# A change to a kernel

A Trainium2 kernel in raw Bass. Each change is traced through the code before it is run; then its result is given, and at the end why.

## The inputs

From the reference program:

~~~python
D_MODEL = 1024
BATCH = 1
SEQ = 1024
DEPTH = 1
D_MIX = 2 * D_MODEL
D_CONV = D_MIX // 2
D_LRU = D_MIX - D_CONV
CONV_GROUPS = 8
LRU_HEADS = 8
LRU_HEAD_DIM = D_LRU // LRU_HEADS
CONV_KERNEL = 31
SHORT_CONV = 4
LRU_C = 8.0
D_IN = 3 * D_CONV + 2 * D_LRU
EPS = 1e-6
GRID_W = 64
CTX_LEN = 256
N_MIXERS = 2
M_HEADS = 4
M_DV = D_MODEL // M_HEADS
M_DK = M_DV // 2
M_CHUNK = 128
M_PROJ = 2 * M_HEADS * M_DK + 2 * M_HEADS * M_DV + 4 * M_HEADS
F_GROUPS = 8
F_GROUP_DIM = D_MODEL // F_GROUPS
FFN_DIM = 2816
CONV_W = 3
_drawn_inputs = setup_inputs
def setup_inputs(seed=0):
    out = dict(first_inputs(seed))
    for name, value in second_inputs(seed + 1).items():
        if name != "x":
            out[name + "_2"] = value
    return out
def setup_inputs(seed=0):
    import zlib
    import numpy as np
    out = dict(_drawn_inputs(seed))
    spreads = {}
    factors = {'dw_b': 3.961,
     'cln_b': 6.651,
     'pw2_b': 3.675,
     'br': 8.0,
     'bi': 5.924,
     'ffn_conv_b_2': 7.823}
    for name, (base, spread) in spreads.items():
        noise = np.random.default_rng([zlib.crc32(name.encode()), seed]).standard_normal(out[name].shape)
        drawn = base * np.exp(spread * noise) if base else spread * noise
        out[name] = __import__('jax').numpy.asarray(drawn.astype(out[name].dtype))
    for name, factor in factors.items():
        out[name] = (out[name] * factor).astype(out[name].dtype)
    return out
~~~

## The kernel

This version passes the check below. Parts that the changes do not touch are left out, as marked.

~~~python
from contextlib import ExitStack
import concourse.bass as bass
from concourse import mybir
F32 = mybir.dt.float32
F32R = mybir.dt.float32r
ALU = mybir.AluOpType
ACT = mybir.ActivationFunctionType
ds = bass.ds
P = 128
EPS = 1e-6
BIG = 1e30
GRID = 64
def block_pair_kernel(nc, A, out):
    x, ctx = A["x"][0], A["ctx_2"][0]
    SEQ, D = x.shape
    CTX = ctx.shape[0]
    KD = D // P
    NT = SEQ // P
# ... lines 19 to 22 left out
    KF = FFN // P
    HEADS, DK, DV = 4, P, D // 4
# ... lines 25 to 31 left out
    VW = DV + 1
# ... lines 33 to 73 left out
    with ExitStack() as ctxs:
# ... lines 75 to 80 left out
        def share(total, *events):
            at_count = 0
            for name, n in events:
                shared[name] = (total, at_count)
                at_count += n
        share("x_high", ("xh_L1", KD), ("xh_G1", KD), ("xh_G2", KD), ("xh_G3", KD), ("xh_c", KD), ("xh_Gx", KD), ("xh_r", NT), ("xh_G6", KD), ("xh_G7", KF))
        share("x_low", ("xl_L1", KD), ("xl_G1", KD), ("xl_G2", KD), ("xl_G3", KD), ("xl_c", KD), ("xl_Gx", KD), ("xl_r", NT), ("xl_G6", KD), ("xl_G7", KF))
        share("dve_stage", *((n, 1) for n in ("stage_zero", "pv", "diag", "ctxn", "pj", "mod_ok", "sc_ok", "var_ok", "n1_ms", "lf_sb", "rows_sb", "rec_zero", "n2_done")))
        share("pe_stage", *((n, 1) for n in ("stage_ps", "r_ps", "ctxT_ps", "mean_ps", "var_ps", "stat1_ps", "stat1_ps2", "stat2_ps", "stat3_ps", "stat4_ps")))
        share("act_stage", *((n, 1) for n in ("rms", "lam_e", "ln_sd", "n1_sd2", "n1_sd1", "f_e", "n2_sd", "n3_sd", "n4_sd")))
        for a, b, n in (("xsh", "w_ok", KD), ("xsl", "va_ok", KD), ("i_ok", "kw_ok", KD), ("r_ok", "t_ps", KD), ("th_ok", "e_ok", KD),
# ... lines 92 to 98 stand in the diff
                sems[name] = sem(name)
            return sems[name]
        BEGIN_AT_ONE = ("ada_used", "ada_summed", "cs_free0", "cs_free1", "res_free0", "res_free1", "msum_ok", "xs_ok",
                        "ri_ps", "lru_out", "lru_y", "vpad_ok", "cs_out", "proj_out0", "proj_out1", "h_out0", "h_out1",
                        "ffn_conv", "ffn_silu", "act_sb",
                        "cs_sb", "ada_sb", "p_ok", "num_free", "yT_free0", "yT_free1", "low_sb0", "low_sb1", "act_out", "bx", "h_sb0", "h_sb1")
        def at(name, n):
            return ev(name), n + (1 if name in BEGIN_AT_ONE else shared.get(name, (name, 0))[1])
        XH = sb("XH", [P, KD, SEQ], F32R)
        XL = sb("XL", [P, KD, SEQ], F32R)
# ... lines 109 to 113 left out
        B1 = sb("B1", [P, KD, SEQ])
        B2 = sb("B2", [P, KD, SEQ])
        VP = SEQ + 32
        LP = SEQ + 4
        SCR = sb("SCR", [P, VP + LP + 5 * SEQ])
# ... lines 119 to 122 left out
        avg = sb("avg", [P, P])
# ... lines 124 to 127 left out
        SC = sb("SC", [P, 9, KD])
# ... lines 129 to 137 left out
        PS = [ctxs.enter_context(nc.psum_tensor(f"PS{b}", [P, SEQ], F32)) for b in range(4)]
        vpad = SCR[:, 0:VP]
        lxpad = SCR[:, VP:VP + LP]
        T = [SCR[:, 0:SEQ], SCR[:, VP:VP + SEQ]] + [SCR[:, VP + LP + SEQ * n:VP + LP + SEQ * (n + 1)] for n in range(5)]
# ... lines 142 to 151 left out
        PIECE = 4 * P
        PIECES = 3 * D // PIECE
        mod_in = [B1[:, 4 * h:4 * h + 4, :].rearrange("p a (b n) -> p (a b) n", n=PIECE) for h in range(2)]
        MOD_PS = PS[2][:, SEQ // 2:SEQ // 2 + 3 * KD]
# ... lines 156 to 187 left out
        NCOL = 3 * 2 * HEADS
        COLS = b1[:, end:end + NCH * NCOL].rearrange("p (c n) -> p c n", n=NCOL)
        ECOL = b2[:, end:end + NCH * 4 * HEADS].rearrange("p (c n) -> p c n", n=4 * HEADS)
        ROWS = b2[0:NCOL, n_loaded + HQ:n_loaded + HQ + ALL]
# ... lines 192 to 197 left out
        taken = [sem("psum_taken0"), sem("psum_taken1")]
# ... lines 199 to 208 left out
        G2, G3 = Product(KD), Product(KD)
# ... lines 210 to 213 left out
        G5 = Product(KD)
        G6 = Product(2 * KF)
        down = [(k, min(KD, KF - k)) for k in range(0, KF, KD)]
        G7 = [Product(KD) for _ in down]
# ... lines 218 to 233 left out
            def link(self, ins):
                self.sig(ins)
                self.wait()
        def bc(a, n):
            return a.rearrange("p (h o) -> p h o", o=1).to_broadcast([a.shape[0], a.shape[1], n])
        def recurrence(eng, prepare, heads, step=None, steps=0):
# ... lines 240 to 262 left out
        def _(sp):
# ... lines 264 to 275 left out
            for q in range(PIECES):
# ... lines 277 to 279 left out
                if q == 1:
                    sp.wait_ge(*at("xT_sb", NT))
                    sp.dma_start(xT_d.rearrange("(k p) t -> p k t", p=P), B2[:]).then_inc(ev("xT_out"), 16)
# ... lines 283 to 292 left out
            def ada_load(j, half):
                sp.wait_ge(*at("ada_summed", 2 * j + half))
                sp.dma_start(b2[:, 0:3 * D].rearrange("p (k n) -> p k n", k=KD),
                             ada_w.rearrange("(k p) n -> p k n", p=P)[:, :, ds(6 * P * j + 3 * P * half, 3 * P)]).then_inc(ev("ada_in"), 16)
# ... lines 297 to 301 left out
            def l1_loads(j, stores):
# ... lines 303 to 306 left out
                else:
                    sp.wait_ge(*at("ctxT_sb", 1))
                    sp.dma_start(ctxT_d.rearrange("(k p) t -> p k t", p=P),
                                 SCR[:, VP:VP + 2 * SEQ].rearrange("p (k t) -> p k t", k=KD)).then_inc(ev("ctxT_out"), 16)
# ... lines 311 to 336 left out
            with sp.Fori(0, KD // 2) as i:
# ... lines 338 to 340 left out
            for s in range(2):
                unit(G3.U + s, s, cols_of(w_out, 0, KD, s * P))
# ... lines 343 to 349 left out
            with sp.Fori(0, KD // 2 - 1) as i:
                for s in range(2):
                    unit(G3.U + 2 + 2 * i + s, s, cols_of(w_out, 0, KD, 2 * P * i + (2 + s) * P))
                    sp.wait_ge(*at(f"res_free{s}", i + 1))
                    sp.dma_start(T[s], xT_d[ds(2 * P * i + (2 + s) * P, P), :]).then_inc(ev(f"res_in{s}"), 16)
            def proj_unit(t, s):
                unit(GxG.U + t, (GxG.U + s) % 2, cols_of(m_in_w, 0, KD, MP - P if isinstance(t, int) and t == 0 else t * P + -P))
            def proj_store(t, s, ctx=False):
                sp.wait_ge(*at("proj_sb", t + 1))
                c0 = 0 if ctx else CTX
# ... lines 360 to 366 stand in the diff
            proj_store(0, 0, True)
            W = ALL // 16
            sp.wait_ge(*at("proj_out0", 16))
# ... lines 370 to 376 stand in the diff
            proj_store(1, 1)
            for t in range(4, 6):
                proj_unit(t, t % 2)
# ... lines 380 to 385 left out
            for t in range(6, Q_TILES + 3):
                proj_unit(t, t % 2)
                proj_store(t - 2, t % 2)
            first = Q_TILES + 1
            with sp.Fori(0, KV_TILES // 2) as i:
                for u in range(2):
                    s = (first + u) % 2
                    proj_unit(2 * i + (first + u + 2), s)
                    proj_store(2 * i + (first + u), s, True)
            first += KV_TILES
            with sp.Fori(0, KD // 2 - 1) as i:
                for u in range(2):
                    s = (first + u) % 2
                    proj_unit(2 * i + (first + u + 2), s)
# ... lines 400 to 490 left out
        def _(pool):
            step = Chain(pool, "pool_step")
            tt = nc.gpsimd.tensor_tensor
            def low(U, slot, kc=KD):
                pool.wait_ge(hi_done, U + 1)
                tt(wl[slot][:, 0:kc, :], raw[slot][:, 0:kc, :], wh[slot][:, 0:kc, :].bitcast(F32), ALU.subtract).then_inc(lo_done, 1)
            pool.sem_inc(lo_done, 2)
            nc.gpsimd.memset(ident[:], 0.0).then_inc(step.sem, 1)
            nc.gpsimd.memset(avg[:], 1.0 / D).then_inc(step.sem, 1)
# ... lines 500 to 515 left out
            nc.gpsimd.memset(msum_t, 0.0).then_inc(ev("msum_zero"), 1)
            nc.gpsimd.memset(vpad[:, 0:TAPS - 1], 0.0).then_inc(ev("pads_zero"), 1)
            nc.gpsimd.memset(lxpad[:, 0:SHORT - 1], 0.0).then_inc(ev("pads_zero"), 1)
            def conv_sum(j):
                pool.wait_ge(*at("conv_ok", j + 1))
                pool.wait_ge(*at("msum_ok", j))
                pool.wait_ge(*at("msum_zero", 1))
                tt(msum_t, msum_t, B1[:, ds(j, 1), :].rearrange("p a t -> p (a t)"), ALU.add).then_inc(ev("msum_ok"), 1)
            def l1_pool(j, summed):
# ... lines 525 to 537 left out
                low(U + 6, 0)
# ... lines 539 to 543 left out
                pool.wait_ge(*at("pads_zero", 2))
                tt(vpad[:, TAPS - 1:TAPS - 1 + SEQ], vc_t, sg_t, ALU.mult).then_inc(ev("vpad_ok"), 1)
            l1_pool(0, False)
            with pool.Fori(1, KD) as j:
                l1_pool(j, True)
            low(G1a.U + 1, (G1a.U + 1) % 2)
# ... lines 550 to 552 left out
            def low_tiles(g, n=None):
                n = n or g.n
                if n >= 2:
                    with pool.Fori(0, n // 2) as i:
                        for s in range(2):
                            low(g.U + 1 + 2 * i + s, (g.U + 1 + s) % 2)
                if n % 2:
                    low(g.U + n, (g.U + n) % 2)
            low(G1a.U + 2, (G1a.U + 2) % 2)
            conv_sum(KD - 1)
            for i in range(2, 4):
                low(G1a.U + 1 + i, (G1a.U + 1 + i) % 2)
            low_tiles(G1b)
            low_tiles(G2)
# ... lines 567 to 579 stand in the diff
                m = M[d]["slots"][slot]
                pool.wait_ge(*at("w_ok", 2 * j + (2 * NC + d + 1)))
                pool.wait_ge(*at("dc_ps", HEADS * 2 * j + HEADS * (2 * NC + d - 1)))
                tt(M[d]["q2"], m["q"], m["U"], ALU.mult).then_inc(ev("q2_ok"), 1)
            with pool.Fori(0, NT // 2) as i:
# ... lines 585 to 590 left out
                tt(o, o, bc(pvec("m_norm_g_2", KD), P), ALU.mult).then_inc(ev("gate_ok"), 1)
            def read_low(c, s):
                pool.wait_ge(*at("xh_r", c + 1))
                tt(XL[:, :, ds(P * c, P)], T[2 + s].rearrange("p (k t) -> p k t", k=KD),
# ... lines 595 to 600 stand in the diff
                for s in range(2):
                    read_low(2 * i + s, s)
                    gate(i + 1, s)
            read_low(NT - 2, 0)
            read_low(NT - 1, 1)
# ... lines 606 to 618 stand in the diff
                if not last:
                    low_tiles(G7[g])
# ... lines 621 to 627 stand in the diff
                        tt(T[0], T[0], T[3], ALU.add).then_inc(ev("zssq_ok"), 1)
        @block.scalar
        def _(act):
            step = Chain(act, "act_step")
# ... lines 632 to 642 left out
            def tiles(g, evac, opened=True, kc=KD, kc_next=KD):
                def pair(i, first, kcs):
                    for s in range(2):
                        if not first:
                            high_at(g.U + 1 + s, i, kcs[s])
                        elif s == 0:
                            high_at(g.U + 2, i, kcs[s])
                        if evac:
                            act.wait_ge(unit_used, 2 * i + (g.U + s + 3))
                            evac(2 * i + s, PS[(g.T + s) % 2], taken[(g.T + s) % 2])
                pair(0, opened, (kc, kc))
                if g.n // 2 > 2:
                    with act.Fori(1, g.n // 2 - 1) as i:
                        pair(i, False, (kc, kc))
                pair(g.n // 2 - 1, False, (kc, kc_next))
            for c in range(NT // 2):
                act.dma_start(B1[:, 2 * c:2 * c + 2, :], x[2 * P * c:2 * P * (c + 1), :].rearrange("(c p) d -> p c d", p=P)).then_inc(ev(f"x_in{c}"), 16)
# ... lines 660 to 682 left out
            def l1_act(j, opened=False):
# ... lines 684 to 695 left out
                f(lxpad[:, SHORT - 1:SHORT - 1 + SEQ], PS[0][:], ACT.Copy).then_inc(ev("lx_sb"), 1)
                act.wait_ge(*at("lx_sb", j + 1))
                act.sem_inc(taken[0], 1)
# ... lines 699 to 707 left out
                act.sem_inc(taken[1], 1)
# ... lines 709 to 716 left out
                f(sg_t, PS[0][:], ACT.Sigmoid).then_inc(taken[0], 1)
# ... lines 718 to 728 left out
                act.sem_inc(taken[1], 1)
# ... lines 730 to 752 left out
            for g, k0 in ((G1a, 0), (G1b, KD // 2)):
                tiles(g, lambda t, ps, tk: f(B2[:, ds(t + k0, 1), :].rearrange("p a t -> p (a t)"), ps[:], ACT.Copy).then_inc(tk, 1), g is G1a)
            second(G2)
            act.wait_ge(*at("var_ps", 1))
# ... lines 757 to 769 left out
            for k in range(KD):
                act.wait_ge(*at("yconv_ok", KD))
                act.wait_ge(unit_used, G2.end)
                f(XH[:, k, :], B1[:, k, :], ACT.Copy).then_inc(ev("xh_G3"), 1)
# ... lines 774 to 788 left out
            for k in range(KD):
                f(XCH[:, k, :], cn[:, k, :], ACT.Identity, scale=SC[:, 4, k:k + 1], bias=ADA[:, k, 1:2]).then_inc(ev("xh_c"), 1)
# ... lines 791 to 795 left out
            act.wait_ge(*at("stat1_ps", 1))
# ... lines 797 to 800 left out
            def proj(t, s, bias, ctx=False, fn=ACT.Identity):
# ... lines 802 to 809 left out
                act.sem_inc(taken[b], 1)
# ... lines 811 to 877 left out
            with act.Fori(0, NT // 2 - 1) as i:
# ... lines 879 to 885 left out
            def y_tiles(i, opened=False):
                if opened:
                    high_at(G5.U + 2, i)
                for s in range(2):
                    if not opened:
                        high_at(G5.U + 1 + s, i)
                    t = 2 * i + s
                    b = (G5.T + s) % 2
                    act.wait_ge(unit_used, 2 * i + (G5.U + s + 3))
                    f(B1[:, ds(t, 1), :].rearrange("p a t -> p (a t)"), PS[b][:], ACT.Copy).then_inc(ev("y_sb"), 1)
# ... lines 896 to 899 left out
                    act.sem_inc(taken[b], 1)
            y_tiles(0, True)
            with act.Fori(1, KD // 2) as i:
                y_tiles(i)
            second(G6)
            act.wait_ge(*at("stat2_ps", 1))
# ... lines 906 to 917 stand in the diff
                act.wait_ge(*at("h2_t", k + 1))
                if k == 0:
                    act.wait_ge(unit_used, G5.end)
                f(XH[:, k, :], T[2 + k % 2], ACT.Identity, bias=ADA[:, 3 * KD + k, 0:1]).then_inc(ev("xh_G6"), 1)
            def ffn_tile(j, opened=False, kc_next=KD):
                high_at(G6.U + 2 if opened else G6.U + 1, j)
# ... lines 924 to 930 left out
                act.sem_inc(taken[b], 1)
                if not opened:
# ... lines 933 to 937 left out
            with act.Fori(1, KF) as j:
                ffn_tile(j)
            n = 0
            for g, (k0, kc) in enumerate(down):
                second(G7[g], kc)
                for k in range(kc):
                    act.wait_ge(*at(f"act_in{n % 2}", 16 * (n // 2 + 1)))
                    if k == 0:
                        act.wait_ge(unit_used, (G6 if g == 0 else G7[g - 1]).end)
# ... lines 947 to 950 left out
                else:
                    for t in range(KD):
# ... lines 953 to 958 left out
                        f(T[3], B1[:, t, :], ACT.Square).then_inc(ev("zsq_ok"), 1)
            act.wait_ge(*at("stat4_ps", 1))
# ... lines 961 to 967 left out
        def _(pe):
            mm = nc.tensor.matmul
            def product(ps, w, kc, X, n, first=0):
# ... lines 971 to 973 left out
                for k in range(kc):
                    for W, Y in ((wh[w], XHt), (wl[w], XHt), (wh[w], XLt)):
                        for c in range(0, n, step_n):
                            last = mm(ps[:, c:c + step_n], W[:, k, :], Y[:, k, c:c + step_n], start=(seen == 0), stop=(seen == total - 1))
                        seen += 1
                return last
            def tile(U, slot, ps, tk, nth, kc=KD, X=(XH, XL), n=SEQ):
                pe.wait_ge(lo_done, U + 3)
                pe.wait_ge(tk, nth + 1)
                product(ps, slot, kc, X, n).then_inc(unit_used, 1)
            def opening(g, ready, kc=KD, before=0):
                pe.wait_ge(lo_done, g.U + 4)
                for s in range(2):
                    pe.wait_ge(taken[(g.T + s) % 2], (g.T + s) // 2 + 1)
                for k in range(kc):
                    pe.wait_ge(*at(ready, before + k + 1))
                    for s in range(2):
                        w, ps = (g.U + s) % 2, PS[(g.T + s) % 2]
                        for n, (W, Y) in enumerate(((wh[w], XH), (wl[w], XH), (wh[w], XL))):
                            for c in range(0, SEQ, 512):
                                last = mm(ps[:, c:c + 512], W[:, k, :], Y[:, k, c:c + 512], start=(k == 0 and n == 0), stop=(k == kc - 1 and n == 2))
                        if k == kc - 1:
                            last.then_inc(unit_used, 1)
# ... lines 997 to 1001 left out
            def stat(ps, src, event):
                for c in range(2):
                    last = mm(ps[:, 512 * c:512 * c + 512], avg[:], src[:, 512 * c:512 * c + 512], start=True, stop=True)
                last.then_inc(ev(event), 1)
            pe.sem_inc(unit_used, 2)
            pe.sem_inc(taken[0], 1)
            pe.sem_inc(taken[1], 1)
            pe.wait_ge(*at("consts", 3))
            for c in range(NT):
# ... lines 1011 to 1014 left out
                for k in range(KD):
                    last = nc.tensor.transpose(PS[c % 2][:, k * P:(k + 1) * P], B1[:, c, k * P:(k + 1) * P], ident[:])
                last.then_inc(ev("xT_ps"), 1)
            pe.wait_ge(*at("stage_in", 16 * len(stage_rows)))
            for t in range(NST):
                last = nc.tensor.transpose(PS[2][:, t * P:(t + 1) * P], SCR[:, t * P:(t + 1) * P], ident[:])
            last.then_inc(ev("stage_ps"), 1)
            pe.wait_ge(*at("diag", 1))
            for c in range(2):
                last = mm(PS[3][:, 512 * c:512 * c + 512], avg[:], T[3][:, 512 * c:512 * c + 512], start=True, stop=True)
            last.then_inc(ev("r_ps"), 1)
            pe.wait_ge(*at("ctxn", 1))
            pe.wait_ge(*at("xT_sb", NT))
            for c in range(NC):
                for k in range(KD):
                    last = nc.tensor.transpose(PS[c][:, k * P:(k + 1) * P], ctx_t[:, c, k * P:(k + 1) * P], ident[:])
            last.then_inc(ev("ctxT_ps"), 1)
            pe.wait_ge(*at("pv", 1))
            for q in range(PIECES):
                pe.wait_ge(*at("mod_sum", q + 1))
                for c in range(4):
                    last = mm(MOD_PS[:, 4 * q + c:4 * q + c + 1], T[4][:, PIECE * (q % 2) + c * P:PIECE * (q % 2) + (c + 1) * P], ones[:], start=True, stop=True)
                last.then_inc(ev("mod_sum_used"), 1)
            def ada(j, half):
                pe.wait_ge(*at("ada_summed", 2 * j + (half + 1)))
                for c in range(3):
                    for v in range(2):
                        last = mm(PS[3][:, 512 * half + 2 * c + v:512 * half + 2 * c + v + 1], ada_acc[:, v, c * P:(c + 1) * P], ones[:], start=True, stop=True)
                last.then_inc(ev("ada_used"), 1)
            def l1_pe(j, opened=False):
# ... lines 1045 to 1052 stand in the diff
                pe.wait_ge(*at("ada_sb", j))
                for c, ps in enumerate((PS[2], PS[3])):
                    for n, (W, Y) in enumerate(((wh[0], xsH), (wl[0], xsH), (wh[0], xsL))):
                        for h in range(0, SEQ, 512):
                            last = mm(ps[:, h:h + 512], W[:, c, :], Y[:, h:h + 512], start=(n == 0), stop=(n == 2))
                last.then_inc(unit_used, 1)
                pe.wait_ge(unit_used, U + 5)
                pe.sem_inc(ev("ri_ps"), 1)
                tile(U + 3, 1, PS[0], taken[0], 2 * j + 1)
                pe.wait_ge(*at("i_ok", j + 1))
                ada(j, 0)
                tile(U + 4, 0, PS[1], taken[1], 2 * j + 1)
                pe.wait_ge(lo_done, U + 5 + 3)
                pe.wait_ge(*at("r_ok", j + 1))
                product(PS[2], 1, KD, (XH, XL), SEQ).then_inc(unit_used, 1)
# ... lines 1068 to 1071 left out
            with pe.Fori(1, KD) as j:
# ... lines 1073 to 1078 left out
            stat(PS[2], msum_t, "mean_ps")
# ... lines 1080 to 1100 left out
            def proj_pairs(first, n, ctx):
                with pe.Fori(0, n // 2) as i:
                    for u in range(2):
                        t = first + u
                        b, w = (GxG.T + t) % 2, (GxG.U + t) % 2
                        if ctx:
                            pe.wait_ge(lo_done, 2 * i + (GxG.U + t + 3))
                            pe.wait_ge(taken[b], i + ((GxG.T + t) // 2 + 1))
# ... lines 1109 to 1113 left out
            DEN = PS[0][:, SEQ - HEADS:SEQ]
            pe.wait_ge(taken[0], (G5.T + 1) // 2 + 1)
            pe.wait_ge(taken[1], G5.T // 2 + 1)
            pe.wait_ge(*at("gate_rows_in", 16))
            for c in range(NCH):
                last = nc.tensor.transpose(PS[1][:, NCOL * c:NCOL * (c + 1)], ROWS[:, P * c:P * (c + 1)], ident[0:NCOL, 0:NCOL])
            last.then_inc(ev("cols_ps"), 1)
            def transposes(k, slot, d, seq):
# ... lines 1122 to 1130 left out
                for h in range(D // P):
                    last = nc.tensor.transpose(PS[1][:, h * P:(h + 1) * P], m["v"][:, h, :], ident[:])
                last.then_inc(ev("t_ps"), 1)
                if seq:
                    if not (isinstance(y, int) and y == 0):
                        pe.wait_ge(*at("p_ok", y))
                    for h in range(HEADS):
                        last = mm(PS[2][:, h * P:(h + 1) * P], m["k"][:, h, :], m["q"][:, h, :], start=True, stop=True)
                    last.then_inc(ev("s_ps"), 1)
            def heads(k, slot, d, seq):
# ... lines 1141 to 1144 left out
                if seq:
# ... lines 1146 to 1148 left out
                    for h in range(HEADS):
                        mm(DEN[:, h:h + 1], m["p"][:, h, :], m["va"][:, h, DV:VW], start=True, stop=False)
                        last = mm(DEN[:, h:h + 1], m["q2"][:, h, :], m["C"][:, h, DV:VW], start=False, stop=True)
                    last.then_inc(ev("den_ps"), 1)
                    pe.wait_ge(*at("num_free", HEADS * y))
                for h in range(HEADS):
                    if seq:
                        num = PS[3][:, DV * h:DV * (h + 1)]
                        mm(num, m["p"][:, h, :], m["va"][:, h, 0:DV], start=True, stop=False)
                        mm(num, m["q2"][:, h, :], m["C"][:, h, 0:DV], start=False, stop=True).then_inc(ev("num_ps"), 1)
                    if h >= 2:
                        pe.wait_ge(*at("c_ok", HEADS * x + (h - 1)))
                    elif not seq:
                        pe.wait_ge(*at("c_ok", HEADS * x))
                    elif h == 1:
                        pe.wait_ge(*at("rec_ok", y + 1))
                    mm(DC[h % 2], m["kw"][:, h, :], m["va"][:, h, :], start=True, stop=True).then_inc(ev("dc_ps"), 1)
# ... lines 1166 to 1168 left out
            with pe.Fori(0, NT // 2) as i:
                for s in range(2):
                    c = 2 * i + s
                    pe.wait_ge(*at("hn_ok", c + 1))
                    pe.wait_ge(*at(f"yT_free{s}", i))
                    for k in range(KD):
                        last = nc.tensor.transpose(PS[s][:, k * P:(k + 1) * P],
                                                   HN[s][:, k * P:(k + 1) * P], ident[:])
                    last.then_inc(ev("hT_ps"), 1)
            half = SEQ // 2
            pe.wait_ge(lo_done, G5.U + 4)
            for c in range(2):
                pe.wait_ge(*at("xl_r", (c + 1) * NT // 2))
                for s in range(2):
                    if c == 0:
                        pe.wait_ge(*at(f"yT_free{s}", NT // 2))
                    w, ps = (G5.U + s) % 2, PS[(G5.T + s) % 2]
                    for k in range(KD):
                        for n, (W, Y) in enumerate(((wh[w], XH), (wl[w], XH), (wh[w], XL))):
                            last = mm(ps[:, half * c:half * (c + 1)], W[:, k, :], Y[:, k, half * c:half * (c + 1)],
                                      start=(k == 0 and n == 0), stop=(k == KD - 1 and n == 2))
                    if c == 1:
                        last.then_inc(unit_used, 1)
# ... lines 1192 to 1199 stand in the diff
                opening(G7[g], "xl_G7", kc, k0)
# ... lines 1201 to 1208 stand in the diff
                    last = nc.tensor.transpose(PS[t % 2][:, k * P:(k + 1) * P], B1[:, k, t * P:(t + 1) * P], ident[:])
                last.then_inc(ev("out_ps"), 1)
        @block.vector
        def _(dve):
            step = Chain(dve, "dve_step")
            V = nc.vector
            def log1p(e, s, z, p):
                step.link(V.tensor_scalar(s, e, 2.0, None, ALU.add))
                step.link(V.reciprocal(s, s))
# ... lines 1218 to 1226 left out
            for c in range(NT):
                dve.wait_ge(*at("xT_ps", c + 1))
                V.tensor_copy(B2[:, :, c * P:(c + 1) * P], PS[c % 2][:].rearrange("p (k t) -> p k t", k=KD)).then_inc(ev("xT_sb"), 1)
            dve.wait_ge(*at("stage_ps", 1))
# ... lines 1231 to 1233 left out
            step.link(V.reciprocal(small[:, 2, 0:NT + NC], small[:, 1, 0:NT + NC]))
# ... lines 1235 to 1252 left out
            dve.wait_ge(*at("ctxT_ps", 1))
# ... lines 1254 to 1283 left out
            dve.wait_ge(*at("r_ps", 1))
# ... lines 1285 to 1288 left out
            for k in range(KD):
                if k >= 2:
                    dve.wait_ge(*at("xl_L1", k - 1))
                V.scalar_tensor_tensor(out=T[5 + k % 2], in0=B2[:, k, :], scalar=SC[:, 0, k:k + 1], in1=PS[3][:], op0=ALU.mult, op1=ALU.mult).then_inc(ev("h_t"), 1)
# ... lines 1293 to 1295 left out
            def short_conv(j):
                step.link(V.tensor_copy(PJd[:, TAPS:NJ], PJ[:, ds(j, 1), TAPS:NJ].rearrange("p a n -> p (a n)")))
                dve.wait_ge(*at("lx_sb", j + 1))
                dve.wait_ge(*at("pads_zero", 2))
                dve.wait_ge(*at("bx", j))
                step.link(V.tensor_scalar(xs_t, lxpad[:, 0:SEQ], PJd[:, TAPS + 1:TAPS + 2], PJd[:, TAPS + SHORT + 1:TAPS + SHORT + 2],
                                          ALU.mult, ALU.add))
                for t in range(1, SHORT):
                    ins = V.scalar_tensor_tensor(out=xs_t, in0=lxpad[:, t:t + SEQ], scalar=PJd[:, TAPS + 1 + t:TAPS + 2 + t],
                                                 in1=xs_t, op0=ALU.mult, op1=ALU.add)
                    if t < SHORT - 1:
                        step.link(ins)
                ins.then_inc(ev("xs_ok"), 1)
# ... lines 1309 to 1324 left out
            def ada_sum(j, half, both):
                dve.wait_ge(*at("ada_in", 32 * j + 16 * (half + 1)))
                dve.wait_ge(*at("ada_used", 2 * j + half))
# ... lines 1328 to 1335 left out
            def ada_copy(j):
                dve.wait_ge(*at("ada_used", 2 * j + 2))
                for half in range(2):
                    ins = V.tensor_copy(ADA[:, ds(6 * j + 3 * half, 3), :], PS[3][:, 512 * half:512 * half + 6].rearrange("p (c t) -> p c t", t=2))
                ins.then_inc(ev("ada_sb"), 1)
            short_conv(0)
            ada_sum(0, 0, True)
            lru(0)
            for first, end, both in ((1, CTX_STEPS + 1, True), (CTX_STEPS + 1, KD, False)):
                n = 1 + (SHORT - 1) + 1 + (TAPS - 1) + 1 + 2 * (KD * (2 if both else 1) - 1)
                with dve.Fori(first, end) as j:
# ... lines 1347 to 1354 stand in the diff
                step.base += first * n
                step.done(end - first)
            ada_sum(KD - 1, 1, False)
# ... lines 1358 to 1362 left out
            stt = V.scalar_tensor_tensor
            step.link(stt(out=SC[:, 4, :], in0=ADA[:, KD:2 * KD, 1], scalar=1.0, in1=pvec("pre_mix_g_2", KD), op0=ALU.add, op1=ALU.mult))
            step.link(stt(out=SC[:, 5, :], in0=ADA[:, KD:2 * KD, 0], scalar=1.0, in1=pvec("pre_mix_g_2", KD), op0=ALU.add, op1=ALU.mult))
            step.link(V.tensor_tensor(SC[:, 5, :], SC[:, 5, :], pvec("final_g", KD), ALU.mult))
            step.link(V.tensor_tensor(SC[:, 6, :], ADA[:, 2 * KD:3 * KD, 0], pvec("post_mix_g_2", KD), ALU.mult))
            step.link(stt(out=SC[:, 7, :], in0=ADA[:, 4 * KD:5 * KD, 0], scalar=1.0, in1=pvec("pre_ffn_g_2", KD), op0=ALU.add, op1=ALU.mult))
            step.link(V.tensor_tensor(SC[:, 8, :], ADA[:, 5 * KD:6 * KD, 0], pvec("post_ffn_g_2", KD), ALU.mult))
            dve.sem_inc(ev("sc_ok"), 1)
            conv(KD - 1)
            dve.wait_ge(*at("mean_ps", 1))
            dve.wait_ge(*at("msum_ok", KD))
            for k in range(KD):
                step.link(V.tensor_tensor(B1[:, k, :], B1[:, k, :], PS[2][:], ALU.subtract))
                if k == 0:
                    step.link(V.tensor_tensor(T[5], B1[:, 0, :], B1[:, 0, :], ALU.mult))
                else:
                    step.link(V.tensor_tensor(T[4], B1[:, k, :], B1[:, k, :], ALU.mult))
# ... lines 1380 to 1386 left out
            for k in range(KD):
                V.tensor_tensor(B1[:, k, :], B1[:, k, :], T[6], ALU.mult).then_inc(ev("ln_t"), 1)
# ... lines 1389 to 1418 left out
            for k in range(KD):
                dve.wait_ge(*at("xh_G3", k + 1))
                V.tensor_tensor(XL[:, k, :], B1[:, k, :], XH[:, k, :].bitcast(F32), ALU.subtract).then_inc(ev("xl_G3"), 1)
            def g3(t, s, i, ps, tk):
# ... lines 1423 to 1426 left out
                stt(out=row, in0=T[2], scalar=SC[:, 1, :][:, ds(t, 1)], in1=T[s], op0=ALU.mult, op1=ALU.add).then_inc(ev("x1_ok"), 1)
# ... lines 1428 to 1438 left out
            dve.wait_ge(*at("stat1_ps", 1))
            step.link(V.tensor_scalar(T[1], PS[2][:], EPS, EPS, ALU.add, ALU.mult))
            dve.wait_ge(*at("stat1_ps2", 1))
# ... lines 1442 to 1445 left out
            def x_low(k):
                dve.wait_ge(*at("xh_Gx", k + 1))
                stt(out=XL[:, k, :], in0=T[4 + k % 2], scalar=ADA[:, k, 0:1], in1=XH[:, k, :].bitcast(F32), op0=ALU.add, op1=ALU.subtract).then_inc(ev("xl_Gx"), 1)
            for k in range(KD):
                if k >= 2:
                    dve.wait_ge(*at("xl_Gx", k - 1))
                stt(out=T[4 + k % 2], in0=B2[:, k, :], scalar=SC[:, 5, k:k + 1], in1=T[1], op0=ALU.mult, op1=ALU.mult).then_inc(ev("x2n"), 1)
# ... lines 1453 to 1458 left out
            for k in range(KD):
                stt(out=B2[:, k, :], in0=B2[:, k, :], scalar=pcol("final_g", k), in1=T[0], op0=ALU.mult, op1=ALU.mult).then_inc(ev("x2_sb"), 1)
# ... lines 1461 to 1463 left out
            stt(out=LS[:, 0, :], in0=LS[:, 0, :], scalar=0.0, in1=LS[:, 4, :], op0=ALU.min, op1=ALU.subtract).then_inc(ev("lf_sb"), 1)
# ... lines 1465 to 1501 left out
            DEN = PS[0][:, SEQ - HEADS:SEQ]
            def col(cols, q, n, d):
                return cols[:, ds(chunk_of(n, d), 1), (2 * q + d) * HEADS:(2 * q + d + 1) * HEADS].rearrange("p a h -> p (a h)")
            def weigh(k, slot, d, seq):
                m, w = M[d]["slots"][slot], M[d]
                n, x, j, y = indices(k, slot, d)
                if seq:
                    dve.wait_ge(*at(f"chunk_in{d}{slot}", 32 * k + 32))
                    step.link(V.tensor_tensor(m["M"], m["M"], bc(col(COLS, 0, n, d), P), ALU.subtract))
                    stt(out=m["M"], in0=m["M"], scalar=0.0, in1=mask[d][:].rearrange("p (o t) -> p o t", o=1).to_broadcast([P, HEADS, P]), op0=ALU.max, op1=ALU.add).then_inc(ev("d_ok"), 1)
# ... lines 1512 to 1517 left out
            def heads(k, slot, d, seq):
                n, x, j, y = indices(k, slot, d)
                if seq:
# ... lines 1521 to 1525 left out
                    V.reciprocal(r, r).then_inc(ev("rec_ok"), 1)
                last = P - 1 if d == 0 else 0
                dve.wait_ge(*at("w_ok", x + 1))
                for h in range(HEADS):
                    dve.wait_ge(*at("dc_ps", HEADS * x + (h + 1)))
                    C = M[d]["C"][:, h, :]
# ... lines 1532 to 1536 left out
            def read_sum(c, s, i):
                dve.wait_ge(*at(f"h_in{s}", 32 * i + 32))
                row = B1[:, ds(c, 1), :]
                V.tensor_tensor(row, row, B2[:, ds(c, 1), :], ALU.add).then_inc(ev("hs_ok"), 1)
            def read_norm(c, s, i):
                dve.wait_ge(*at("hrms", c + 1))
                step.link(V.reciprocal(small[:, 5, 0:HEADS], small[:, 4, 0:HEADS]))
# ... lines 1544 to 1546 left out
                V.tensor_tensor(HN[s].rearrange("p (h e) -> p h e", h=HEADS), B1[:, ds(c, 1), :].rearrange("p a (h e) -> p (a h) e", h=HEADS),
                                bc(small[:, 5, 0:HEADS], DV), ALU.mult).then_inc(ev("hn_ok"), 1)
            def read_gate(c, s, i):
# ... lines 1550 to 1552 left out
                V.tensor_tensor(T[2 + s], PS[s][:], T[s], ALU.mult).then_inc(ev("yT_ok"), 1)
                dve.wait_ge(*at("yT_ok", c + 1))
                dve.sem_inc(ev(f"yT_free{s}"), 1)
# ... lines 1556 to 1559 left out
            with dve.Fori(0, NT // 2 - 1) as i:
# ... lines 1561 to 1563 left out
                    read_sum(2 * i + s + 2, s, i + 1)
                    read_norm(2 * i + s + 2, s, i + 1)
            step.done(NT // 2 - 1)
            read_gate(NT - 2, 0, NT // 2 - 1)
# ... lines 1568 to 1582 stand in the diff
            def h2_low(k):
                dve.wait_ge(*at("xh_G6", k + 1))
                stt(out=XL[:, k, :], in0=T[2 + k % 2], scalar=ADA[:, 3 * KD + k, 0:1], in1=XH[:, k, :].bitcast(F32),
                    op0=ALU.add, op1=ALU.subtract).then_inc(ev("xl_G6"), 1)
            for k in range(KD):
                if k >= 2:
                    dve.wait_ge(*at("xl_G6", k - 1))
                stt(out=T[2 + k % 2], in0=B2[:, k, :], scalar=SC[:, 7, k:k + 1], in1=T[6], op0=ALU.mult, op1=ALU.mult).then_inc(ev("h2_t"), 1)
# ... lines 1591 to 1597 left out
            with dve.Fori(0, KF) as j:
                step.loop(j, 1)
                dve.wait_ge(*at("g_sb", 2 * j + 2))
                step.link(stt(out=grid(T[1])[:, :, 1:GRID], in0=grid(T[0])[:, :, 0:GRID - 1], scalar=pcol("ffn_conv_w", j),
                              in1=grid(T[1])[:, :, 1:GRID], op0=ALU.mult, op1=ALU.add))
                stt(out=grid(T[1])[:, :, 0:GRID - 1], in0=grid(T[0])[:, :, 1:GRID], scalar=pcol("ffn_conv_w", j + 2 * KF),
# ... lines 1604 to 1610 left out
                dve.sem_inc(taken[b], 1)
            step.done(KF)
            n = 0
            for g, (k0, kc) in enumerate(down):
# ... lines 1615 to 1618 left out
                def down_evac(t, s, i, ps, tk, g=g):
                    row = B1[:, ds(t, 1), :].rearrange("p a t -> p (a t)")
                    ins = V.tensor_copy(row, ps[:]) if g == 0 else V.tensor_tensor(row, ps[:], row, ALU.add)
                    ins.then_inc(ev("z_ok"), 1)
                    dve.wait_ge(*at("z_ok", t + (g * KD + 1)))
# ... lines 1624 to 1633 stand in the diff
        "m_in_w_2", "m_in_b_2", "m_norm_g_2", "m_out_w_2"]
def kernel(**inputs):
    import numpy as _np
    import concourse.bacc as _bacc
# ... lines 1638 to 1650 left out
~~~

## The check

Each version is built for the chip and then run in the instruction-level simulator with its race detector on. The run must end, and the outputs must be finite and agree with the reference within bounds. A version can fail by a data race, a semaphore race, a deadlock, NaN or inf, wrong values, a read of memory that it has not written, or a refusal by the build. The simulator fills memory that was never written with NaN and refuses most reads of bytes that still belong to an earlier tile.

## Change 1, to the kernel above

~~~diff
--- before.py
+++ after.py
@@ -92,7 +92,7 @@
                         ("m2", "q2_ok", KD), ("mult_ok", "d_ok", KD), ("lx_sb", "s_ps", KD), ("ls_sb", "den_ps", KD), ("a_ok", "num_ps", KD),
                         ("xT_ps", "gate_ok", NT), ("xT_sb", "hs_ok", NT)):
             share(f"{a}_then_{b}", (a, n), (b, 0))
-        share("pool_stage", ("msum_zero", 1), ("pads_zero", 2), ("xssq_zero", 1))
+        share("pool_stage", ("msum_zero", 1), ("pads_zero", 2))
         def ev(name):
             name = shared.get(name, (name, 0))[0]
             if name not in sems:
@@ -360,7 +360,7 @@
                 dst, src = (proj_d[GATE_ROW:MP, c0:ALL], stage[s][P - 4 * HEADS:P, c0:ALL]) if isinstance(t, int) and t == 0 else \
                     (proj_d[ds(t * P + -P, P), c0:ALL], stage[s][:, c0:ALL])
                 sp.dma_start(dst, src).then_inc(ev(f"proj_out{s}"), 16)
-            for t in range(3):
+            for t in range(4):
                 proj_unit(t, t % 2)
             sp.wait_ge(*at("x2_sb", KD))
             sp.dma_start(x2_d.rearrange("(k p) t -> p k t", p=P), B2[:]).then_inc(ev("x2_out"), 16)
@@ -370,7 +370,6 @@
             for d in range(2):
                 r = GATE_ROW + (2 * d + 1) * HEADS
                 sp.dma_start(LS[64 * d:64 * d + 64, 0, :], proj_d[r:r + HEADS, :].rearrange("h (a w) -> (h a) w", w=W)).then_inc(ev("f_in"), 16)
-            proj_unit(3, 1)
             sp.wait_ge(*at("x2_out", 16))
             sp.dma_start(RI[0:HEADS, :], proj_d[GATE_ROW:GATE_ROW + HEADS, :]).then_inc(ev("rows_in"), 16)
             sp.dma_start(UN[0][32:32 + HEADS, :], proj_d[GATE_ROW + 2 * HEADS:GATE_ROW + 3 * HEADS, :]).then_inc(ev("rows_in"), 16)
@@ -567,13 +566,19 @@
             pool.wait_ge(*at("xl_G2", KD))
             nc.gpsimd.memset(T[4], 0.0).then_inc(ev("ssq_ok"), 1)
             nc.gpsimd.memset(T[6], 0.0).then_inc(ev("ssq_ok"), 1)
-            with pool.Fori(0, KD // 2) as i:
+            def x1_sums(i, opened=False):
                 for s in range(2):
-                    low(G3.U + 1 + 2 * i + s, (G3.U + 1 + s) % 2)
+                    if not opened:
+                        low(G3.U + 1 + 2 * i + s, (G3.U + 1 + s) % 2)
                     pool.wait_ge(*at("sq_ok", 2 * i + s + 1))
                     pool.wait_ge(*at("ssq_ok", 2 * (2 * i + s) + 2))
                     tt(T[4], T[4], T[3], ALU.add).then_inc(ev("ssq_ok"), 1)
                     tt(T[6], T[6], T[5], ALU.add).then_inc(ev("ssq_ok"), 1)
+            for u in range(1, 3):
+                low(G3.U + u, (G3.U + u) % 2)
+            x1_sums(0, True)
+            with pool.Fori(1, KD // 2) as i:
+                x1_sums(i)
             low_tiles(GxG)
             low_tiles(Gx)
             def q2(j, d, slot):
@@ -595,6 +600,7 @@
                    XH[:, :, ds(P * c, P)].bitcast(F32), ALU.subtract).then_inc(ev("xl_r"), 1)
                 pool.wait_ge(*at("xl_r", c + 1))
                 pool.sem_inc(ev(f"low_sb{s}"), 1)
+            low(G5.U + 1, (G5.U + 1) % 2)
             gate(0, 0)
             gate(0, 1)
             with pool.Fori(0, NT // 2 - 1) as i:
@@ -606,13 +612,17 @@
             pool.wait_ge(*at("yT_ok", NT))
             pool.wait_ge(*at("xl_r", NT))
             nc.gpsimd.memset(T[4], 0.0).then_inc(ev("yssq_ok"), 1)
-            nc.gpsimd.memset(T[5], 0.0).then_inc(ev("xssq_zero"), 1)
-            with pool.Fori(0, KD // 2) as i:
+            def y_sums(i, opened=False):
                 for s in range(2):
-                    low(G5.U + 1 + 2 * i + s, (G5.U + 1 + s) % 2)
+                    if not opened:
+                        low(G5.U + 1 + 2 * i + s, (G5.U + 1 + s) % 2)
                     pool.wait_ge(*at("ysq_ok", 2 * i + s + 1))
                     pool.wait_ge(*at("yssq_ok", 2 * i + s + 1))
                     tt(T[4], T[4], T[3], ALU.add).then_inc(ev("yssq_ok"), 1)
+            low(G5.U + 2, G5.U % 2)
+            y_sums(0, True)
+            with pool.Fori(1, KD // 2) as i:
+                y_sums(i)
             low_tiles(G6)
             for g in range(len(down)):
                 last = g == len(down) - 1
@@ -621,7 +631,10 @@
                 else:
                     nc.gpsimd.memset(T[0], 0.0).then_inc(ev("zssq_ok"), 1)
                     for t in range(KD):
-                        if t < KD - 1:
+                        if t == 0:
+                            for u in range(1, 3):
+                                low(G7[g].U + u, (G7[g].U + u) % 2, down[g][1])
+                        elif 2 <= t < KD - 1:
                             low(G7[g].U + 1 + t, (G7[g].U + 1 + t) % 2, down[g][1])
                         pool.wait_ge(*at("zsq_ok", t + 1))
                         pool.wait_ge(*at("zssq_ok", t + 1))
@@ -906,12 +919,10 @@
             f(T[6], PS[2][:], ACT.Sqrt, bias=eps[:]).then_inc(ev("n2_sd"), 1)
             for k in range(KD):
                 act.wait_ge(*at("x3_sb", k + 1))
-                if k == 0:
-                    act.wait_ge(*at("stat2_ps", 1))
                 if k >= 2:
-                    act.wait_ge(*at("xssq_ok", k - 1))
+                    act.wait_ge(*at("xsq_used", k - 1))
                 f(T[2 + k % 2], B2[:, k, :], ACT.Square).then_inc(ev("xsq_ok"), 1)
-            act.wait_ge(*at("stat3_ps", 1))
+            act.wait_ge(*at("xsq_used", KD))
             act.wait_ge(*at("n2_done", 1))
             f(T[6], PS[3][:], ACT.Sqrt, bias=eps[:]).then_inc(ev("n3_sd"), 1)
             for k in range(KD):
@@ -1045,8 +1056,8 @@
                 U = 6 * j
                 if not opened:
                     tile(U, 0, PS[0], taken[0], 2 * j)
+                    tile(U + 1, 1, PS[1], taken[1], 2 * j)
                     ada(j + -1, 1)
-                    tile(U + 1, 1, PS[1], taken[1], 2 * j)
                 pe.wait_ge(lo_done, U + 2 + 3)
                 pe.wait_ge(*at("xsl", j + 1))
                 pe.wait_ge(*at("cs_sb", j))
@@ -1192,8 +1203,11 @@
             tiles(G5)
             pe.wait_ge(*at("yssq_ok", KD + 1))
             stat(PS[2], T[4], "stat2_ps")
-            pe.wait_ge(*at("xssq_ok", KD))
-            stat(PS[3], T[5], "stat3_ps")
+            for k in range(KD):
+                pe.wait_ge(*at("xsq_ok", k + 1))
+                for c in range(2):
+                    last = mm(PS[3][:, 512 * c:512 * c + 512], avg[:], T[2 + k % 2][:, 512 * c:512 * c + 512], start=(k == 0), stop=(k == KD - 1))
+                last.then_inc(ev("xsq_used"), 1)
             opening(G6, "xl_G6")
             tiles(G6)
             for g, (k0, kc) in enumerate(down):
@@ -1201,8 +1215,8 @@
                 tiles(G7[g], kc=kc)
             pe.wait_ge(*at("zssq_ok", KD + 1))
             stat(PS[2], T[0], "stat4_ps")
-            pe.wait_ge(*at("fin_ok", KD))
             for t in range(NT):
+                pe.wait_ge(*at("fin_ok", KD * (1 + t // (NT // 2))))
                 if t >= 2:
                     pe.wait_ge(*at("fin_sb", t - 1))
                 for k in range(KD):
@@ -1347,8 +1361,8 @@
                     step.loop(j, n)
                     step.base -= first * n
                     ada_sum(j + -1, 1, both)
+                    short_conv(j)
                     ada_copy(j + -1)
-                    short_conv(j)
                     ada_sum(j, 0, both)
                     conv(j + -1)
                     lru(j)
@@ -1568,15 +1582,11 @@
             read_gate(NT - 1, 1, NT // 2 - 1)
             dve.wait_ge(*at("n2_sd", 1))
             step.link(V.reciprocal(T[6], T[6]))
-            dve.wait_ge(*at("xssq_zero", 1))
             for k in range(KD):
                 dve.wait_ge(*at("y_sb", KD))
                 step.link(V.tensor_tensor(B1[:, k, :], B1[:, k, :], T[6], ALU.mult))
                 dve.wait_ge(*at(f"x2_in{k % 2}", 16 * (k // 2 + 1)))
                 stt(out=B2[:, k, :], in0=B1[:, k, :], scalar=SC[:, 6, k:k + 1], in1=T[k % 2], op0=ALU.mult, op1=ALU.add).then_inc(ev("x3_sb"), 1)
-                dve.wait_ge(*at("xsq_ok", k + 1))
-                V.tensor_tensor(T[5], T[5], T[2 + k % 2], ALU.add).then_inc(ev("xssq_ok"), 1)
-                dve.wait_ge(*at("xssq_ok", k + 1))
             dve.sem_inc(ev("n2_done"), 1)
             dve.wait_ge(*at("n3_sd", 1))
             step.link(V.reciprocal(T[6], T[6]))
@@ -1624,10 +1634,12 @@
                     dve.sem_inc(tk, 1)
                 tiles(G7[g], down_evac)
             dve.wait_ge(*at("n4_sd", 1))
-            step.link(V.reciprocal(T[6], T[6]))
-            for k in range(KD):
-                step.link(V.tensor_tensor(B1[:, k, :], B1[:, k, :], T[6], ALU.mult))
-                stt(out=B1[:, k, :], in0=B1[:, k, :], scalar=SC[:, 8, k:k + 1], in1=B2[:, k, :], op0=ALU.mult, op1=ALU.add).then_inc(ev("fin_ok"), 1)
+            for c in range(2):
+                half = slice(c * SEQ // 2, (c + 1) * SEQ // 2)
+                step.link(V.reciprocal(T[6][:, half], T[6][:, half]))
+                for k in range(KD):
+                    step.link(V.tensor_tensor(B1[:, k, half], B1[:, k, half], T[6][:, half], ALU.mult))
+                    stt(out=B1[:, k, half], in0=B1[:, k, half], scalar=SC[:, 8, k:k + 1], in1=B2[:, k, half], op0=ALU.mult, op1=ALU.add).then_inc(ev("fin_ok"), 1)
 _INS = ["x", "c", "norm_g", "mod_w", "mod_b", "w_in", "dw_w", "dw_b", "cln_g", "cln_b", "pw2_w", "pw2_b", "sc_w", "sc_b",
         "wr", "br", "wi", "bi", "lam", "w_out", "final_g", "c_2", "ctx_2", "c_ctx_2", "ada_w_2", "ada_b_2", "pre_mix_g_2",
         "post_mix_g_2", "pre_ffn_g_2", "post_ffn_g_2", "ffn_up_w_2", "ffn_conv_w_2", "ffn_conv_b_2", "ffn_down_w_2",
~~~

### Trace

1. The hunks, in order.
 - `share("pool_stage", ...)` loses `xssq_zero`.
 - The sync queue issues `proj_unit(3)` inside `range(4)`, before the x2 store, and no longer after the `f_in` loads.
 - Pool: `low(G3.U + 2)` moves ahead of sum 0 (`x1_sums`; T[4], T[6], `wl`, `lo_done`).
 - Pool: `low(G5.U + 1)` moves ahead of `gate(0, 0)`.
 - Pool: the T[5] memset goes, and `low(G5.U + 2)` comes before `y_sums(0, True)`.
 - Pool: in the last G7 group, lows U+1 and U+2 both come at t = 0.
 - Scalar: `xssq_ok` and `stat3_ps` waits become `xsq_used`; the k = 0 wait on `stat2_ps` goes.
 - Tensor: `tile(U + 1)` moves before `ada(j + -1, 1)`.
 - Tensor: `stat(PS[3], T[5], "stat3_ps")` is replaced by eight accumulating steps into PS[3] from T[2], T[3], each raising `xsq_used`.
 - Tensor: `fin_ok` is awaited in two halves.
 - Vector: `short_conv(j)` moves before `ada_copy(j + -1)`; the T[5] additions go; the final normalisation is split in two column halves.

2. The pool stage. Its list was msum_zero at 0, pads_zero at 1 and 2, xssq_zero at 3. The removed entry was last, so no other offset moves. Its increment (`memset(T[5], 0.0)`) and its wait (`dve.wait_ge(*at("xssq_zero", 1))`) both go. Closed.

3. `proj_unit(3)` earlier. Can the sync queue block on it before `x2_sb`? A two-slot scheme implies that unit GxG.U+3 reuses the slot of GxG.U+1, whose low part is the first `low` in `low_tiles(GxG)`. Nothing printed ties that low to the x2 store. The body of `unit` is left out, so this stays as a small risk.

4. `x1_sums`. Units lowered before: U+1, sum 0, U+2, sum 1, U+3, sum 2, and so on. Now: U+1, U+2, sums 0 and 1, then for i = 1 U+3, sum 2, U+4, sum 3; at i = 3, U+7 and U+8. The count is still eight. Slots: `(G3.U + u) % 2` for u = 1, 2 matches the old parity. The scalar side, if it follows `tiles` with `opened`, does `high_at(g.U + 2, i)` before any evacuation, so low U+2 does not depend on sum 0. Scalar's G3 lines are left out.

5. G5 lows. `y_tiles(0, True)` does `high_at(G5.U + 2, i)` before the first copy, so `low(G5.U + 2, G5.U % 2)` before `y_sums(0, True)` meets its `hi_done`. For i = 1..3 the lows are U+3 to U+8, as before. The earlier `low(G5.U + 1)` needs scalar to have done the high part of G5.U+1 before its read loop at `with act.Fori(0, NT // 2 - 1)`. Those lines are left out. If that high part followed the loop, pool would block `gate` and the loop would starve. Open, not a finding.

6. G7 lows: t = 0 gives U+1, U+2; t = 1 none; t = 2..6 give U+3..U+7; t = 7 none. Seven lows, as before.

7. Layer 1 reordering. For j ≥ 1, tensor does tile U, tile U+1, `ada(j-1, 1)`. Vector does `ada_sum(j-1, 1)`, `short_conv(j)`, `ada_copy(j-1)`. Does a cycle form? `short_conv(j)` waits `lx_sb` j+1, which comes from tile U, issued before the `ada`. `ada` waits `ada_summed` 2(j-1)+2, raised by the `ada_sum` that precedes `short_conv`. `ada_copy` waits `ada_used` 2(j-1)+2, raised by that `ada`. Tensor writes PS[3] again only after `pe.wait_ge(*at("ada_sb", j))`, begun at one: value j+1, that is copy j-1 done. `ada_copy` has no `step.link`, so chain counts stay. Closed.

8. The new square sum. Scalar writes T[2 + k % 2] and raises `xsq_ok`; tensor waits `xsq_ok` k+1, multiplies by `avg` and raises `xsq_used`. At k = 2 scalar waits `xsq_used` ≥ 1, at k = 7 ≥ 6: the slot's earlier reader is finished. `xsq_used` is a fresh name with offset 0. Operands are fp32 in SBUF, and each 512-column half is one 2 KiB bank. The Trainium skill's PSUM page says `first_mm` clears its bank's bits and later matmuls add; the two halves occupy different banks, so k = 0 opens each once. Closed.

9. Is the k = 0 wait on `stat2_ps` still needed for T[3], which pool read in `y_sums`? Scalar already waited for stat2_ps before `f(T[6], PS[2][:], ACT.Sqrt...` to produce n2_sd, and stat2 follows `yssq_ok` KD+1. T[2] and T[3] are rewritten by `h2_t` only after `n3_sd`, which follows `xsq_used` KD. Closed.

10. The removed event `stat3_ps`: does its offset matter as in step 2? The unchanged line is `share("pe_stage", *((n, 1) for n in ("stage_ps", "r_ps", "ctxT_ps", "mean_ps", "var_ps", "stat1_ps", "stat1_ps2", "stat2_ps", "stat3_ps", "stat4_ps")))`. In `share`, `at_count` grows by n per name: stage_ps 0, r_ps 1, ctxT_ps 2, mean_ps 3, var_ps 4, stat1_ps 5, stat1_ps2 6, stat2_ps 7, stat3_ps 8, stat4_ps 9. `at` returns n plus the offset, so `act.wait_ge(*at("stat4_ps", 1))` awaits 10.

11. Increments now reaching that semaphore: stage 1, r 2, ctxT 3, mean 4, var 5, stat1 6, stat1_ps2 7, stat2 8. The statement that made 9, `stat(PS[3], T[5], "stat3_ps")`, is deleted, and the new steps increment `xsq_used`, another semaphore. Then `stat(PS[2], T[0], "stat4_ps")` brings it to 9. No later event of this list exists. Each listed name counts 1, and the pre-change kernel used all ten, so no unseen line supplies a spare. Wait 10 against a final 9.

12. Consequence. Scalar stops at `stat4_ps`, so `n4_sd` is never raised, vector stops at `dve.wait_ge(*at("n4_sd", 1))`, `fin_ok` stays 0 and tensor stops at its first `fin_ok` wait. The run cannot end. `act_stage` and `dve_stage` lose no member: `n2_done` is still raised.

13. The final halves, briefly: the first 512 columns serve tiles t = 0..3 at `fin_ok` 8, the rest t = 4..7 at 16. B1 halves are disjoint. This part is sound, but is never reached.

14. Weighing. The short count on `pe_stage` is certain on every schedule and blocks the tail. The G5 low and `proj_unit(3)` are unproven, and would also end as hangs. No race or wrong value is established earlier. The forecast is a deadlock: scalar waits for 10 on a semaphore that ends at 9.

Verdict before the run: it deadlocks (chance of passing: 3 in 100).

### Result

The version failed with a data race.

~~~text
PsumBankConflict: PSUM bank conflict (core 0): DVE READ(PS1) and the earlier PE WRITE(PS1) both use PSUM bank 2, partitions 0-31, and nothing orders them: the earlier instruction is PE instruction #5613 and engine DVE is only synchronized with PE instructions through #5610.
Prior Instruction I-5752 :  PE Matmult out=[dt.float32@PS1_set:[[1024, 128], [1, 512]]] in=[dt.float32r@XL_set:[[8192, 128], [1, 512]], dt.float32r@wh1_set:[[1024, 128], [1, 128]]] start_tensor_calc=False stop_tensor_calc=False tile_size=(128, 128) tile_position=(0, 0) 
Current Instruction I-8990 : DVE TensorTensor wait:S[low_sb1]>=4 out=[dt.float32@SCR_set+3108:[[7204, 128], [1, 1024]]] in=[dt.float32@PS1_set:[[1024, 128], [1, 1024]], dt.float32@SCR_set+1056:[[7204, 128], [1, 1024]]] op=AluOpType.mult  update:S[yT_ok]++1
~~~

## Trying a fix

The last read_gate (low_sb1>=4, begun at one) reads PS[1] unordered after PE #5613. That write takes wh1 and XL at k = 0 with start and stop False: likely the third matmul after #5610, so G5's s = 0 uses PS[(G5.T + 0) % 2] = PS[1]. Yet s = 0 waits for yT_free0, the other bank. Previously low(G5.U + 1) followed pool's yT_ok NT wait, and lo_done G5.U + 4 hid the mismatch; the line before gate(0, 0) removed that cover. Each opening write must follow the last read of its own bank; indexing the event by bank gives that and keeps the earlier low. The other printed waits match their banks. Independently, steps 10 to 12 found stat3_ps without a producer; its share entry must go too.

~~~diff
--- before.py
+++ after.py
@@ -87,5 +87,5 @@
         share("x_low", ("xl_L1", KD), ("xl_G1", KD), ("xl_G2", KD), ("xl_G3", KD), ("xl_c", KD), ("xl_Gx", KD), ("xl_r", NT), ("xl_G6", KD), ("xl_G7", KF))
         share("dve_stage", *((n, 1) for n in ("stage_zero", "pv", "diag", "ctxn", "pj", "mod_ok", "sc_ok", "var_ok", "n1_ms", "lf_sb", "rows_sb", "rec_zero", "n2_done")))
-        share("pe_stage", *((n, 1) for n in ("stage_ps", "r_ps", "ctxT_ps", "mean_ps", "var_ps", "stat1_ps", "stat1_ps2", "stat2_ps", "stat3_ps", "stat4_ps")))
+        share("pe_stage", *((n, 1) for n in ("stage_ps", "r_ps", "ctxT_ps", "mean_ps", "var_ps", "stat1_ps", "stat1_ps2", "stat2_ps", "stat4_ps")))
         share("act_stage", *((n, 1) for n in ("rms", "lam_e", "ln_sd", "n1_sd2", "n1_sd1", "f_e", "n2_sd", "n3_sd", "n4_sd")))
         for a, b, n in (("xsh", "w_ok", KD), ("xsl", "va_ok", KD), ("i_ok", "kw_ok", KD), ("r_ok", "t_ps", KD), ("th_ok", "e_ok", KD),
@@ -1193,5 +1193,5 @@
                 for s in range(2):
                     if c == 0:
-                        pe.wait_ge(*at(f"yT_free{s}", NT // 2))
+                        pe.wait_ge(*at(f"yT_free{(G5.T + s) % 2}", NT // 2))
                     w, ps = (G5.U + s) % 2, PS[(G5.T + s) % 2]
                     for k in range(KD):
~~~

Both yT_free counts reach 5 after four reads, so either bank's first write follows its last read; both tiles together follow yT_ok NT, as before. No read_gate waits on G5, so no cycle forms. The stat4_ps wait becomes 9, which its own increment reaches. The remaining risk is in the parts after the first fault, never run: the accumulated squares, the G7 lows against left-out scalar lines, and the two final halves. All recount well. Chance of passing: 86 in 100.

The patched version passed the check.

The pass confirms both edits together; neither was tested alone, and the patched version was not run on a chip. The value of `G5.T` stands in left-out lines, but the pass supports reading it as odd: for an even `G5.T` the new index would equal `s`, and the patch would leave the waits of these writes as they were. The patch cures the race: each first G5 write now follows the last read of its own bank, and the hoisted `low(G5.U + 1, ...)` stays. For s = 0 it gives up only an overlap that was never safe. That no `read_gate` waits on G5 rested partly on left-out lines; the completed run agrees.

## Why change 1 failed

By the Trainium skill's PSUM page, a TensorE write and a VectorE read in one bank and quadrant must be ordered. On a chip that page gives `PSUM_COLLISION` and wrong read data, and the gate could also read overwritten values; harm, not run. Before the change, pool's program order behind `yT_ok` NT protected these lines. For the second fault, a wait's offset may count only increments that some instruction still makes.

The trace in hindsight. Step 5 went wrong. It quotes the earlier `low(G5.U + 1)` but asks only whether pool would block `gate`; it never asks which wait the old position supplied. Setting the printed `yT_free{s}` beside `PS[(G5.T + s) % 2]` shows that the remaining guard fails for an odd G5.T. Step 14's "No race or wrong value is established earlier" rested on that gap, and its ranking is wrong.

Steps 10 to 12 recount correctly, and the hang they find is real by the code, but it lies later than the race. The patched version removes it together with the race, so no run showed it alone. Of step 14's two unproven places, the G5 low is the one whose move caused the reported failure, but as a race and not as a hang; `proj_unit(3)` was not reported, and the patched version passed with it in its new place.

To carry over. When an increment such as a `lo_done` step is hoisted past a wait, list every wait on that semaphore and check that the instructions behind it are still ordered after the earlier uses of each buffer they touch that conflict with them, by the remaining waits or through another chain. A remaining wait must guard the same buffer index as the access, unless another chain orders the access after that buffer's last conflicting use; here, at s = 0, `yT_free{s}` against `PS[(G5.T + s) % 2]` had neither.
